# A change to a kernel

A Trainium2 kernel in Tile. Each change is traced through the code before it is run; then its result is given, and at the end why.

## The inputs

From the reference program:

~~~python
D_MODEL = 1024
BATCH = 1
SEQ = 1024
DEPTH = 1
D_ATTN = D_MODEL // 2
HEAD_DIM_A = 64
N_HEADS_A = D_ATTN // HEAD_DIM_A
DILATED_BRANCHES = ((128, 1), (512, 4), (2048, 16))
BAND_BLOCK = 128
D_MLSTM = D_MODEL // 2
N_HEADS_M = 4
HEAD_DIM_M = D_MLSTM // N_HEADS_M
CONV_WIDTH = 4
MLSTM_CHUNK = 128
D_MIX = D_ATTN + D_MLSTM
PROJ_WIDTHS = (D_ATTN, D_ATTN, D_ATTN, D_MLSTM, D_MLSTM, D_MLSTM, N_HEADS_M, N_HEADS_M)
N_EXPERTS = 32
TOP_K = 4
D_EXPERT = D_MODEL
SWIGLU_LIMIT = 7.0
SWIGLU_ALPHA = 1.702
MOE_BLOCK = 128
DEEPNORM_ALPHA = (2 * DEPTH) ** 0.25
DEEPNORM_BETA = (8 * DEPTH) ** -0.25
LN_EPS = 1e-5
RMS_EPS = 1e-6
kernel_name = "hymba_dilated_mlstm_moe_deepnorm"
~~~

The reference program's inputs, by name, type and shape:

~~~text
x: float32 [1, 1024, 1024]
w_in: float32 [1, 1024, 3080]
conv_w: float32 [1, 4, 512]
conv_b: float32 [1, 512]
w_mq: float32 [1, 4, 128, 128]
w_mk: float32 [1, 4, 128, 128]
b_igate: float32 [1, 4]
b_fgate: float32 [1, 4]
mnorm_g: float32 [1, 512]
w_out: float32 [1, 1024, 1024]
ln1_g: float32 [1, 1024]
ln1_b: float32 [1, 1024]
w_router: float32 [1, 1024, 32]
b_router: float32 [1, 32]
w_gate: float32 [1, 32, 1024, 1024]
b_gate: float32 [1, 32, 1024]
w_up: float32 [1, 32, 1024, 1024]
b_up: float32 [1, 32, 1024]
w_down: float32 [1, 32, 1024, 1024]
b_down: float32 [1, 32, 1024]
ln2_g: float32 [1, 1024]
ln2_b: float32 [1, 1024]
~~~

## The kernel

This version passes the check below. Parts that the changes do not touch are left out, as marked.

~~~python
from contextlib import ExitStack
import numpy as np
import concourse.bass as bass
import concourse.tile as tile
from concourse import mybir
from concourse.bass import ds
F32 = mybir.dt.float32
F32R = mybir.dt.float32r
BF = mybir.dt.bfloat16
I32 = mybir.dt.int32
U32 = mybir.dt.uint32
AF = mybir.ActivationFunctionType
OP = mybir.AluOpType
AX = mybir.AxisListType
PSUM = bass.MemoryType.PSUM
DRAM = bass.MemoryType.DRAM
SP = mybir.EngineType.SP
POOL = mybir.EngineType.Pool
S = 1024
D = 1024
NT = S // 128
E = 32
TOPK = 4
ALPHA = 2.0 ** 0.25
LN_EPS = 1e-5
RMS_EPS = 1e-6
NEG = -1.0e30
LIMIT = 7.0
GATE_MAX = float(LIMIT / (1.0 + np.exp(-1.702 * LIMIT)))
C_IG = 3072
FOLDS = {"m": 1, "w": 2, "f": 4}
BLOCKS = [("m", "m")] + [("m", "w")] * 2 + [("m", "f")] * 13 + [("m",)] * 16
CAP = [sum(128 // FOLDS[u] for u in b) for b in BLOCKS]
XC = 1
N_PTS = 3
N_S = 3
N_PT = 2
N_RAW = 12
N_SPLIT = 8
ORDER = [p for i in range(14) for p in (16 + i, i)] + [14, 30, 15, 31]
FIN = ["gg", "vg", "gg", "vv", "vg", "vv", "vv", "vv"]
CONST_COLS = {}
def make_consts():
    p = np.arange(128)[:, None]
    cols = {}
    cols["ident"] = (p == np.arange(128)[None]).astype(np.float32)
    cols["iota_m0"] = np.broadcast_to(1 + np.arange(128)[None], (128, 128))
    cols["iota_m1"] = np.broadcast_to(129 + np.arange(128)[None], (128, 128))
    cols["iota_f"] = np.broadcast_to(129 + np.arange(128)[None] % 32, (128, 128))
    cols["iota_w"] = np.broadcast_to(129 + np.arange(128)[None] % 64, (128, 128))
    cols["upper"] = (p < np.arange(128)[None]).astype(np.float32)
    cols["maskT"] = np.where(p <= np.arange(128)[None], 0.0, NEG)
    cols["iota_e"] = np.broadcast_to(np.arange(E)[None], (128, E))
    cols["revkey"] = np.broadcast_to(E - 1 - np.arange(E)[None], (128, E))
    cols["revcol"] = E - 1 - p % E
    blk = np.arange(128)[None]
    cols["iota_blk"] = np.where(blk // E == p // E, blk % E, -1)
    cols["pcol"] = p
    cols["dum_m"] = 1024 + p
    cols["dum_f"] = 1024 + p % 32
    cols["dum_w"] = 1024 + p % 64
    cols["mul_m"] = np.ones((128, 1))
    cols["mul_f"] = np.full((128, 1), 4)
    cols["mul_w"] = np.full((128, 1), 2)
    cols["add_m"] = np.zeros((128, 1))
    cols["add_f"] = p // 32
    cols["add_w"] = p // 64
    cols["e_col"] = p % E
    cols["one_e"] = np.ones((128, E))
    cols["cap"] = np.broadcast_to(np.array(CAP)[None], (128, E))
    cols["grp"] = np.where(p // 3 == np.arange(128)[None] // 32, 1, 0)
    cols["grw"] = np.where(p // 3 == np.arange(128)[None] // 64, 1, 0)
    cols["odd"] = p % 2
    cols["it32"] = np.broadcast_to(32 * np.arange(E)[None], (128, E))
    off, parts = 0, []
    for k, v in cols.items():
        v = np.asarray(v, np.float32)
        CONST_COLS[k] = (off, v.shape[1])
        off += v.shape[1]
        parts.append(v)
    q = np.arange(128)[:, None]
    c = np.arange(1024)[None]
    d = q + 128 * (7 - c // 128) - c % 128
    cnt = ((d >= 0) & (d <= 128)).astype(int) + ((d >= 0) & (d <= 512) & (d % 4 == 0)) + ((d >= 0) & (d % 16 == 0))
    amask = np.where(cnt > 0, np.log(np.maximum(cnt, 1)), NEG).astype(np.float32)
    rows = np.zeros((4, 2, S), np.float32)
    rows[:, 0] = (np.arange(S) % 128 != 0)
    rows[:, 1] = np.where(np.arange(S) % 128 == 0, NEG, 0.0)
    return np.ascontiguousarray(np.concatenate(parts, 1)), amask, rows
CONSTS, AMASK, GROWS = make_consts()
class Build:
    def __init__(self, nc, tc, I, out):
        self.nc, self.tc, self.I, self.out = nc, tc, I, out
    def split(self, hi, lo, src):
        self.nc.scalar.copy(hi, src)
        self.lastv = self.nc.vector.tensor_tensor(lo, src, hi.bitcast(F32), op=OP.subtract)
    def after(self, later, earlier, kind=mybir.DependencyClass.NoSync):
        self.tc.add_manual_dep(later.ins, earlier.ins.name,
                               mybir.DependencyInfo(kind, mybir.DependencyReason.DATA), reason="order")
    def log_exp_tables(self, last):
        load = self.nc.scalar.preload_act_table_set("natural_log_exp_and_others")
        self.after(load, last)
        return load
    def run(self):
        nc, tc, I = self.nc, self.tc, self.I
        self.dram = tc.alloc_tile_pool(name="dram", bufs=1, space=DRAM)
        self.cp = tc.alloc_tile_pool(name="const", bufs=1)
        cst = self.cp.tile([128, CONSTS.shape[1]], F32, name="cst")
        self.cst = cst
        self.C = {k: cst[:, o:o + n] for k, (o, n) in CONST_COLS.items()}
        self.moe(*self.mixer())
        self.cp.release()
        self.dram.release()
    def mixer(self):
        nc, tc, I, C = self.nc, self.tc, self.I, self.C
        dram = self.dram
        hs = self.hs = dram.tile([1152, D], F32, name="hs")
        acc = self.acc = dram.tile([1152, D], F32, name="acc")
        xcT = dram.tile([512, S], F32, name="xcT")
        vmd = dram.tile([S, 512], F32, name="vmd")
        vad = dram.tile([S, 512], F32, name="vad")
        omg = dram.tile([S, 512], F32, name="omg")
        qd = dram.tile([8, 2, 64, S], F32, name="qd")
        kd = dram.tile([8, 2, 64, S], F32, name="kd")
        mixd = dram.tile([S, D], F32, name="mixd")
        nmd = dram.tile([4, S], F32, name="nmd")
        wid = dram.tile([4, S], F32, name="wid")
        dcd = dram.tile([4, NT], F32, name="dcd")
        bsp = self.bsp = dram.tile([E, 3, 2, D], BF, name="bsp")
        bsf = self.bsf = dram.tile([E, 4, 3, 2, 256], BF, name="bsf")
        ident = C["ident"]
        p0 = tc.alloc_tile_pool(name="mp0", bufs=1, space=PSUM)
        pa = tc.alloc_tile_pool(name="pa", bufs=1, side="right")
        xh = pa.tile([128, 8, S], F32R, name="xh")
        xl = pa.tile([128, 8, S], F32R, name="xl")
        self.pq = tc.alloc_tile_pool(name="pq1", bufs=1, side="right")
        n_raw, n_ch = 3, 4
        def chunk(shape, name):
            n = int(np.prod(shape[1:]))
            pad = [128] + shape[1:-1] + [1040 * shape[-1] // n]
            raw = self.pq.tile(shape, F32, name="wraw", bufs=n_raw, padded_shape=pad)
            hi = self.pq.tile(shape, F32R, name="whi", bufs=n_ch, padded_shape=pad)
            lo = self.pq.tile(shape, F32R, name="wlo", bufs=n_ch, padded_shape=pad)
            return raw, hi, lo
        def ev_tok(dst):
            def f(t, accs):
                e = self.pq.tile([128, 512], F32, name="ev", tag="ev", bufs=4)
                nc.scalar.copy(e, accs[0])
                nc.sync.dma_start(dst[t * 128:(t + 1) * 128, :], e)
            return f
        vacc = [p0.tile([128, 512], F32, name=f"v{t}") for t in range(NT)]
        ch = None
        for k in range(8):
            if k % 2 == 0:
                ch = chunk([128, 2, 512], "v")
            raw, hi, lo = ch
            xr = self.pq.tile([128, S], F32, name="wraw", bufs=3, padded_shape=[128, 1040])
            nc.sync.dma_start(raw[:, k % 2], I["w_in"][k * 128:(k + 1) * 128, 1024:1536])
            for hs_ in ([slice(0, 512), slice(512, S)] if k == 0 else [slice(0, S)]):
                nc.sync.dma_start(xr[:, hs_], I["xT"][k * 128:(k + 1) * 128, hs_])
            if k == 1:
                nc.sync.dma_start(self.cst, I["consts"])
            self.split(hi[:, k % 2], lo[:, k % 2], raw[:, k % 2])
            self.split(xh[:, k, 0:512], xl[:, k, 0:512], xr[:, 0:512])
            self.split(xh[:, k, 512:], xl[:, k, 512:], xr[:, 512:])
            for t in range(NT):
                ts_ = slice(t * 128, (t + 1) * 128)
                for i, (a, b) in enumerate(((xh, hi), (xh, lo), (xl, hi))):
                    nc.tensor.matmul(vacc[t], a[:, k, ts_], b[:, k % 2], start=(k == 0 and i == 0),
                                     stop=(k == 7 and i == 2))
                if k == 7:
                    ev_tok(vad)(t, [vacc[t]])
        p0.release()
        ps = tc.alloc_tile_pool(name="mps", bufs=1, space=PSUM, reuse_waits="tile")
        n_acc = 4
        def load_group(c0, width):
            hi, lo = [], []
            for j in range(4):
                raw, h, l = chunk([128, 2, width], "w")
                nc.sync.dma_start(raw, I["w_in"][j * 256:(j + 1) * 256, c0:c0 + width].rearrange(
                    "(k p) f -> p k f", p=128))
                self.split(h, l, raw)
                hi.append(h)
                lo.append(l)
            return hi, lo
        def s_group(c0, width, evict):
            hi, lo = load_group(c0, width)
            half = width if width <= 512 else width // 2
            nh = width // half
            for t in range(NT):
                accs = [ps.tile([128, half], F32, name="acc", bufs=n_acc, padded_shape=[128, 512])
                        for _ in range(nh)]
                ts_ = slice(t * 128, (t + 1) * 128)
                for k in range(8):
                    wh, wl = hi[k // 2][:, k % 2, :], lo[k // 2][:, k % 2, :]
                    for i, (a, b) in enumerate(((xh, wh), (xh, wl), (xl, wh))):
                        for n in range(nh):
                            nc.tensor.matmul(accs[n], a[:, k, ts_], b[:, n * half:(n + 1) * half],
                                             start=(k == 0 and i == 0), stop=(k == 7 and i == 2))
                evict(t, accs)
        def w_tile(w_at, n, evict):
            a_ = ps.tile([128, 512], F32, name="acc", bufs=n_acc)
            ns = slice(n * 512, (n + 1) * 512)
            for k in range(8):
                wh, wl = w_at(k)
                for i, (w, x) in enumerate(((wh, xh), (wh, xl), (wl, xh))):
                    nc.tensor.matmul(a_, w, x[:, k, ns], start=(k == 0 and i == 0), stop=(k == 7 and i == 2))
            evict(a_)
        def w_group(c0, evict):
            hi, lo = load_group(c0, 512)
            for f in range(4):
                fs = slice(f * 128, (f + 1) * 128)
                for n in range(2):
                    w_tile(lambda k: (hi[k // 2][:, k % 2, fs], lo[k // 2][:, k % 2, fs]), n,
                           lambda a_: evict(f, n, a_))
        pg = tc.alloc_tile_pool(name="pg", bufs=1)
        mg = pg.tile([128, 512], F32, name="mg")
        nc.sync.dma_start(mg, I["mnorm_g"].to_broadcast([128, 512]))
        bg = pg.tile([128, 8], F32, name="bg")
        nc.sync.dma_start(bg, I["b_if"].to_broadcast([128, 8]))
        gtok = pg.tile([128, NT, 8], F32, name="gtok")
        def ev_om(t, accs):
            so = pg.tile([128, 512], F32, name="so", bufs=2)
            nc.scalar.activation(so[:, :260], accs[0], AF.Sigmoid)
            nc.scalar.activation(so[:, 260:], accs[1][:, :252], AF.Sigmoid)
            nc.vector.tensor_tensor(gtok[:, t, :], accs[1][:, 252:260], bg, op=OP.add)
            nc.vector.tensor_tensor(so, so, mg, op=OP.mult)
            nc.sync.dma_start(omg[t * 128:(t + 1) * 128, :], so)
        s_group(2560, 520, ev_om)
        cw = pg.tile([128, 4, 4], F32, name="cw")
        nc.sync.dma_start(cw, I["conv_wT"].rearrange("(f p) j -> p f j", p=128))
        cb = pg.tile([128, 4, 1], F32, name="cb")
        nc.sync.dma_start(cb, I["conv_b"].rearrange("(f p) j -> p f j", p=128))
        xms = {}
        def ev_xm(f, n, a_):
            if n == 0:
                xms[f] = pg.tile([128, 3 + S], F32, name="xm", bufs=2)
                nc.vector.memset(xms[f][:, :3], 0.0)
            xm = xms[f]
            nc.scalar.copy(xm[:, 3 + n * 512:3 + (n + 1) * 512], a_)
            if n == 1:
                y = pg.tile([128, S], F32, name="cy", bufs=2)
# ... lines 243 to 246 left out
                s_ = pg.tile([128, S], F32, name="cs", bufs=1)
# ... lines 248 to 253 left out
        bt = pg.tile([2 * E, D], F32, name="bt")
        nc.sync.dma_start(bt, I["b_gu"].rearrange("e w f -> (e w) f"))
        nc.vector.tensor_scalar(bt, bt, C["odd"][0:2 * E], None, op0=OP.add)
        b3 = pg.tile([2 * E, 3, D], BF, name="b3")
# ... lines 258 to 265 left out
        gr = pg.tile([4, 2, S], F32, name="gr")
        nc.sync.dma_start(gr, I["grows"])
        ip = pg.tile([4, S], F32, name="ip")
        fp = pg.tile([4, S], F32, name="fp")
        for g, dst in ((0, ip), (1, fp)):
            for hf in range(2):
                pt = ps.tile([4, 512], F32, name="m", bufs=1, padded_shape=[128, 512])
# ... lines 273 to 276 left out
        ga = pg.tile([4, S], F32, name="ga")
        gb = pg.tile([4, S], F32, name="gb")
        nc.vector.scalar_tensor_tensor(ga, fp, -1.0, fp, op0=OP.mult, op1=OP.max)
        self.after(nc.scalar.activation(ga, ga, AF.Exp, scale=-1.0), self.tables)
# ... lines 281 to 285 left out
        mm = pg.tile([4, 1 + NT], F32, name="mm")
# ... lines 287 to 292 left out
        st = pg.tile([128, S], F32, name="st")
# ... lines 294 to 298 left out
        dc = pg.tile([4, NT], F32, name="dc")
# ... lines 300 to 308 left out
        colt = self.cp.tile([128, NT, 4, 4], F32, name="colt")
        for hf in range(2):
            pt = ps.tile([128, 4, 4, 32], F32, name="m", bufs=1)
# ... lines 312 to 315 left out
        dcb = self.cp.tile([128, 4, NT], F32, name="dcb")
        nc.sync.dma_start(dcb, dcd[None, :, :].to_broadcast([128, 4, NT]))
        pg.release()
        def qk_proj(j):
# ... lines 320 to 329 left out
            for w, dst, scale in ((0, qd, 0.125), (1, kd, 1.0)):
                for n in range(2):
                    ns = slice(n * 512, (n + 1) * 512)
                    def evict(a_):
                        h_ = self.pq.tile([128, 512], F32R, name="qh", tag="ev", bufs=4)
                        l_ = self.pq.tile([128, 512], F32R, name="ql", tag="ev", bufs=4)
                        nc.scalar.activation(h_, a_, AF.Copy, scale=scale)
                        nc.vector.scalar_tensor_tensor(l_, a_, scale, h_.bitcast(F32), op0=OP.mult, op1=OP.subtract)
                        for h in range(2):
                            nc.sync.dma_start(dst[2 * j + h, 0, :, ns], h_[64 * h:64 * h + 64].bitcast(F32))
                            nc.sync.dma_start(dst[2 * j + h, 1, :, ns], l_[64 * h:64 * h + 64].bitcast(F32))
                    w_tile(lambda k: (hi[k // 4][:, k % 4, w], lo[k // 4][:, k % 4, w]), n, evict)
        po = tc.alloc_tile_pool(name="po", bufs=1, reuse_waits="tile")
        am = po.tile([128, S], F32, name="am")
        nc.sync.dma_start(am, I["amask"])
        def operands(j):
            o = {"v": po.tile([128, NT, 128], F32, name="av", bufs=1)}
            for h in range(2):
                o[h] = [po.tile([128, S], F32R, name=f"a{n}{h}", bufs=1) for n in ("q", "kh", "kl")]
                q, kh, kl = o[h]
                nc.sync.dma_start(q.bitcast(F32), qd[2 * j + h].rearrange("a e t -> (a e) t"))
                for a in range(2):
                    nc.sync.dma_start(kh[64 * a:64 * a + 64].bitcast(F32), kd[2 * j + h, 0])
                    nc.sync.dma_start(kl[64 * a:64 * a + 64].bitcast(F32), kd[2 * j + h, 1])
            nc.sync.dma_start(o["v"], vad[:, j * 128:(j + 1) * 128].rearrange("(j p) e -> p j e", p=128))
            return o
# ... lines 356 to 359 left out
        self.pq = tc.alloc_tile_pool(name="pq2", bufs=1, side="right", reuse_waits="tile")
        n_raw, n_ch = 2, 2
        ps.release()
        ps = tc.alloc_tile_pool(name="aps", bufs=1, space=PSUM, reuse_waits="tile")
        n_acc = 1
        pm = tc.alloc_tile_pool(name="pm", bufs=1, reuse_waits="tile")
        wq = pm.tile([128, 4, 128], F32, name="wq")
        wk = pm.tile([128, 4, 128], F32, name="wk")
        nc.sync.dma_start(wq, I["w_mq"].rearrange("h e f -> e h f"))
        nc.sync.dma_start(wk, I["w_mk"].rearrange("h e f -> e h f"))
        Ct = pm.tile([128, 4, 129], F32, name="Ct")
        maskT = C["maskT"][:, None, :].to_broadcast([128, 4, 128])
        def mlstm(c):
            cs = slice(c * 128, (c + 1) * 128)
            xc = pm.tile([128, 4, 128], F32, name="xc", bufs=XC)
            nc.sync.dma_start(xc, xcT[:, cs].rearrange("(h e) t -> e h t", e=128))
            va = pm.tile([128, 4, 129], F32, name="va", bufs=XC)
            nc.gpsimd.memset(va[:, :, 128:129], 1.0)
            nc.sync.dma_start(va[:, :, 0:128], vmd[cs, :].rearrange("t (h f) -> t h f", h=4))
            og = pm.tile([128, 4, 128], F32, name="og", bufs=1)
            nc.sync.dma_start(og, omg[cs, :].rearrange("t (h f) -> t h f", h=4))
            nm = pm.tile([128, 4, 128], F32, name="nm", bufs=1)
            nc.sync.dma_start(nm, nmd[None, :, cs].to_broadcast([128, 4, 128]))
            mt = lambda: ps.tile([128, 4, 128], F32, name="m", bufs=1)
# ... lines 384 to 386 left out
            qT = pm.tile([128, 4, 128], F32, name="qT")
# ... lines 388 to 391 left out
            kT = pm.tile([128, 4, 128], F32, name="kT")
# ... lines 393 to 396 left out
            kw = pm.tile([128, 4, 128], F32, name="kw")
            nc.vector.tensor_tensor(kw, tp, colt[:, c, 3, :, None].to_broadcast([128, 4, 128]), op=OP.mult)
            nc.gpsimd.tensor_tensor(nm, nm, maskT, op=OP.add)
            w_ = pm.tile([128, 4, 128], F32, name="w")
# ... lines 401 to 406 left out
            if c:
                wi = pm.tile([128, 4, 128], F32, name="wi", bufs=1)
                nc.sync.dma_start(wi, wid[None, :, cs].to_broadcast([128, 4, 128]))
                nc.gpsimd.tensor_tensor(wi, qT, wi, op=OP.mult)
            num = pm.tile([128, 4, 129], F32, name="num")
            for hp in range(2):
                np_ = ps.tile([128, 2, 129], F32, name="m", bufs=1, padded_shape=[128, 2, 256])
# ... lines 414 to 419 left out
            sm = pm.tile([128, 2, 4], F32, name="sm", bufs=2)
# ... lines 421 to 424 left out
            sq = pm.tile([128, 128], F32, name="sq")
            ms = pm.tile([128, 2, 4], F32, name="ms", bufs=2)
# ... lines 427 to 436 left out
            if c < NT - 1:
                for hp in range(2):
                    cp_ = ps.tile([128, 2, 129], F32, name="m", bufs=1, padded_shape=[128, 2, 256])
# ... lines 440 to 447 left out
        pt_ = tc.alloc_tile_pool(name="pt", bufs=1, reuse_waits="tile")
        def scores(o, g):
            P = {}
            rl = pt_.tile([128, 4, 2], F32, name="rl", bufs=3)
            for i in range(4 * g, 4 * g + 4):
                nk = (i + 1) * 128
                off = S - nk
                for h in range(2):
                    q, kh, kl = o[h]
                    p = P[h, i] = pt_.tile([128, nk], F32, name=f"p{i}", bufs=2)
                    mx = pt_.tile([128, 4], F32, name="mx", bufs=4)
                    for n, a in enumerate(range(0, nk, 512)):
                        b = min(nk, a + 512)
                        s_ = ps.tile([128, 512], F32, name="s", bufs=N_S)
# ... lines 462 to 472 left out
        def values(j, o, g, P, rl):
            oT = ps.tile([128, 512], F32, name="pv", bufs=1)
            nk = 4 * g + 4
            for k in range(nk):
# ... lines 477 to 479 left out
                for h in range(2):
                    tp = ps.tile([128, 4, 128], F32, name="pT", bufs=N_PT)
                    for i in range(i0, nk):
                        nc.tensor.transpose(tp[:, i - i0], P[h, i][:, k * 128:(k + 1) * 128], ident)
                    t = pt_.tile([128, 4, 128], F32, name="pTs", bufs=N_PTS)
# ... lines 485 to 493 left out
            os_ = pt_.tile([128, 512], F32, name="os", bufs=1)
            nc.scalar.copy(os_, oT)
            tp = ps.tile([128, 4, 128], F32, name="pT", bufs=N_PT)
            for i in range(4):
                nc.tensor.transpose(tp[:, i], os_[:, i * 128:(i + 1) * 128], ident)
            ao = pt_.tile([128, 4, 2, 64], F32, name="ao", bufs=1)
# ... lines 500 to 519 left out
        pw = tc.alloc_tile_pool(name="pw", bufs=1, side="right", reuse_waits="tile")
        woh = pw.tile([128, 8, D], F32R, name="woh")
        wol = pw.tile([128, 8, D], F32R, name="wol")
        for k in range(8):
            raw = pw.tile([128, D], F32, name="woraw", bufs=2)
            nc.sync.dma_start(raw, I["w_out"][k * 128:(k + 1) * 128, :])
            self.split(woh[:, k, :], wol[:, k, :], raw)
        px = tc.alloc_tile_pool(name="px", bufs=1, side="right", reuse_waits="tile")
# ... lines 528 to 530 left out
        px2 = tc.alloc_tile_pool(name="px2", bufs=1, side="right", reuse_waits="tile")
        self.pk = tc.alloc_tile_pool(name="pk", bufs=1, reuse_waits="tile")
        self.ph = tc.alloc_tile_pool(name="ph", bufs=1, reuse_waits="tile")
        pc = tc.alloc_tile_pool(name="pc", bufs=1, reuse_waits="tile")
        tiles = []
        def load_tile(t):
            ts_ = slice(t * 128, (t + 1) * 128)
            mx = px.tile([128, D], F32, name="mixt", bufs=2)
            nc.sync.dma_start(mx, mixd[ts_, :])
            xt = px.tile([128, D], F32, name="xt", bufs=2)
            nc.sync.dma_start(xt, I["x"][ts_, :])
            tiles.append((mx, xt))
        load_tile(0)
        wr = pc.tile([128, 8, E], F32, name="wr")
        nc.sync.dma_start(wr, I["w_router"].rearrange("(k p) e -> p k e", p=128))
        br = pc.tile([128, E], F32, name="br")
        nc.sync.dma_start(br, I["b_router"].to_broadcast([128, E]))
        g1 = pc.tile([128, D], F32, name="g1")
        b1 = pc.tile([128, D], F32, name="b1")
        nc.sync.dma_start(g1, I["ln1_g"].to_broadcast([128, D]))
        nc.sync.dma_start(b1, I["ln1_b"].to_broadcast([128, D]))
        bdr = pc.tile([128, D], F32, name="bdr")
# ... lines 553 to 555 left out
        bdh = self.bdh = self.ph.tile([128, D], F32R, name="bdh")
        bdl = self.bdl = self.ph.tile([128, D], F32R, name="bdl")
        self.split(bdh, bdl, bdr)
        self.route_init()
        zr = pc.tile([128, D], F32, name="zr")
# ... lines 561 to 564 left out
        def mixed(t):
            if t:
                load_tile(t)
            mh = px.tile([128, 8, 128], F32R, name="mh", bufs=2)
            ml = px2.tile([128, 8, 128], F32R, name="ml", bufs=2)
            for g in range(2):
                tp = ps.tile([128, 4, 128], F32, name="s", bufs=N_S)
                for j in range(4):
                    nc.tensor.transpose(tp[:, j], tiles[t][0][:, (4 * g + j) * 128:(4 * g + j + 1) * 128], ident)
                self.split(mh[:, 4 * g:4 * g + 4], ml[:, 4 * g:4 * g + 4], tp)
            mT[t] = mh, ml
        def project(t, n):
            if n == 0:
                zs[t] = px2.tile([128, D], F32, name="z", bufs=2)
            mh, ml = mT[t]
            ns = slice(n * 512, (n + 1) * 512)
            a_ = ps.tile([128, 512], F32, name=("acc", "s")[n], bufs=(n_acc, N_S)[n])
            for k in range(8):
                for i, (a, b) in enumerate(((mh, woh), (mh, wol), (ml, woh))):
                    nc.tensor.matmul(a_, a[:, k], b[:, k, ns], start=(k == 0 and i == 0),
                                     stop=(k == 7 and i == 2))
            nc.vector.scalar_tensor_tensor(zs[t][:, ns], tiles[t][1][:, ns], ALPHA, a_, op0=OP.mult, op1=OP.add)
        def norm(t):
            z = zs[t]
            st = pc.tile([128, 2, 6], F32, name="ln_st", bufs=2)
            mv = pc.tile([128, 4], F32, name="ln_mv", bufs=2)
# ... lines 591 to 595 left out
            def centred():
                for ns in halves:
                    nc.vector.scalar_tensor_tensor(z[:, ns], z[:, ns], mv[:, 0:1], g1[:, ns],
                                                   op0=OP.subtract, op1=OP.mult)
            self.rsqrt(mv[:, 2:3], mv[:, 1:2], pc, [128, 1], between=centred)
            hh = self.ph.tile([128, D], F32, name="hh", bufs=3)
# ... lines 602 to 605 left out
        def route(t):
            hT = pc.tile([128, 8, 128], F32, name="hT", bufs=2)
            for g in range(2):
                tp = ps.tile([128, 4, 128], F32, name="pT", bufs=N_PT)
# ... lines 610 to 612 left out
            lp = ps.tile([128, E], F32, name="pv", bufs=1, padded_shape=[128, 512])
            for k in range(8):
                nc.tensor.matmul(lp, hT[:, k], wr[:, k], start=k == 0, stop=k == 7)
            lg = pc.tile([128, E], F32, name="lg", bufs=2)
# ... lines 617 to 636 left out
        def rest():
            self.residual(NT - 1, hl[NT - 1], self.ph, ps, True)
            self.ph.release()
            self.pd = tc.alloc_tile_pool(name="pd", bufs=1, reuse_waits="tile")
        return ps, rest
    def rsqrt(self, out, v, pool, shape, tables=None, between=lambda: None):
        nc = self.nc
        a = pool.tile(shape, F32, name="rs_a", bufs=2)
        b = pool.tile(shape, F32, name="rs_b", bufs=2)
# ... lines 646 to 654 left out
    def moe(self, ps, rest):
        nc, tc = self.nc, self.tc
        self.pr = tc.alloc_tile_pool(name="pr", bufs=1, side="right", reuse_waits="tile")
        pe = tc.alloc_tile_pool(name="pe", bufs=1, side="right", reuse_waits="tile")
        ps = self.experts(pe, ps, rest)
        self.spill(pe, ps)
        self.pd.release()
        pe.release()
        self.pr.release()
        self.finish()
        self.pk.release()
        ps.release()
    def route_init(self):
        nc, C, pk, ph = self.nc, self.C, self.pk, self.ph
        up = self.up = pk.tile([128, 128], BF, name="up")
        nc.vector.tensor_copy(up, C["upper"])
        ones = self.ones = pk.tile([128, 128], BF, name="ones")
        nc.vector.memset(ones, 1.0)
        self.grp = pk.tile([12, 128], BF, name="grp")
        nc.vector.tensor_copy(self.grp, C["grp"][0:12])
        self.grw = pk.tile([6, 128], BF, name="grw")
        nc.vector.tensor_copy(self.grw, C["grw"][0:6])
        self.grT = ph.tile([128, S], F32R, name="grT")
        self.cm = ph.tile([128, NT + 1, E], BF, name="cm")
        nc.vector.memset(self.cm[:, 0], 0.0)
        aux = self.aux = pk.tile([128, NT, E, 6], BF, name="aux")
# ... lines 681 to 684 left out
    def route_tile(self, t, lg, pool, ps):
        nc, C, cm = self.nc, self.C, self.cm
        mx = pool.tile([128, 8], F32, name="r_mx", bufs=2)
        ix = pool.tile([128, 8], U32, name="r_ix", bufs=2)
        nc.vector.max(mx, lg)
        nc.vector.max_index(ix, mx, lg)
        ixf = pool.tile([128, TOPK], F32, name="r_ixf", bufs=2)
        nc.vector.tensor_copy(ixf, ix[:, 0:TOPK])
        oh = pool.tile([128, TOPK, E], F32, name="r_oh", bufs=2)
        nc.vector.tensor_tensor(oh, C["iota_e"][:, None, :].to_broadcast([128, TOPK, E]),
                                ixf[:, :, None].to_broadcast([128, TOPK, E]), op=OP.is_equal)
        mb = pool.tile([128, E], BF, name="r_mb", bufs=2)
        with nc.allow_low_precision("zeros and ones"):
            nc.vector.tensor_reduce(mb, oh.rearrange("p k e -> p e k"), axis=AX.X, op=OP.add)
        rk = ps.tile([128, E], F32, name="pv", bufs=1, padded_shape=[128, 512])
# ... lines 700 to 702 left out
        gr = pool.tile([128, 4, E], F32, name="r_gr", bufs=2)
        nm = pool.tile([128, 3], F32, name="r_nm", bufs=2)
        nc.vector.tensor_scalar(nm[:, 0:1], mx[:, 0:1], -1.0, None, op0=OP.mult)
        g4 = pool.tile([128, TOPK], F32, name="r_g4", bufs=2)
# ... lines 707 to 710 left out
        gp = pool.tile([128, E], F32, name="r_gp", bufs=2)
        nc.vector.tensor_reduce(gp, oh.rearrange("p k e -> p e k"), axis=AX.X, op=OP.add)
        gb = pool.tile([128, 3, E], BF, name="r_gb", bufs=2)
# ... lines 714 to 719 left out
        tp = ps.tile([128, 128], F32, name="m", bufs=1, padded_shape=[128, 512])
        nc.tensor.transpose(tp, gr.rearrange("p a e -> p (a e)"), C["ident"])
        nc.scalar.copy(self.grT[:, t * 128:(t + 1) * 128], tp)
    def route_end(self, pool, ps):
        nc, C, pk = self.nc, self.C, self.pk
        c8 = pool.tile([128, 4, E], BF, name="r_c8")
        nc.vector.tensor_copy(c8, self.cm[:, NT:NT + 1].to_broadcast([128, 4, E]))
        cn = ps.tile([128, E + 1], F32, name="pv", bufs=1, padded_shape=[128, 512])
        nc.tensor.matmul(cn[:, 0:E], self.ones, c8[:, 0], start=True, stop=True)
        nc.tensor.matmul(cn[:, E:], c8.rearrange("p a e -> p (a e)"), self.ones[:, 0:1], start=True, stop=True)
        cnt = pool.tile([128, E + 1], F32, name="r_cnt")
        nc.vector.tensor_copy(cnt, cn)
        key = pool.tile([128, E + 2], F32, name="r_key")
        nc.vector.scalar_tensor_tensor(key[:, 0:E], cnt[:, 0:E], float(E), C["revkey"], op0=OP.mult, op1=OP.add)
        nc.vector.scalar_tensor_tensor(key[:, E:E + 1], cnt[:, E:], float(E), C["revcol"], op0=OP.mult, op1=OP.add)
        big = pool.tile([128, E], F32, name="r_big")
        nc.vector.scalar_tensor_tensor(big, key[:, 0:E], key[:, E:E + 1], C["one_e"], op0=OP.is_gt, op1=OP.mult,
                                       accum_out=key[:, E + 1:])
        P = pool.tile([128, 128], F32R, name="r_P")
        nc.vector.tensor_scalar(P, C["iota_blk"], key[:, E + 1:], None, op0=OP.is_equal)
        P32 = P[0:E, 0:E].bitcast(F32)
        ep = ps.tile([1, E], F32, name="acc", bufs=1, padded_shape=[128, 512])
        nc.tensor.matmul(ep, C["e_col"][0:E], P32, start=True, stop=True)
        self.eid = pk.tile([1, E], I32, name="eid")
        nc.vector.tensor_copy(self.eid, ep)
        pp = [ps.tile([128, 4, 128], F32, name="s", bufs=N_S) for _ in range(2)]
        for t in range(NT):
            nc.tensor.matmul(pp[t // 4][:, t % 4], self.grT[:, t * 128:(t + 1) * 128], P, start=True, stop=True)
        rkp = self.rkp = pk.tile([128, NT, E], F32, name="rkp")
# ... lines 749 to 753 left out
        cc = pool.tile([E, 2, 128], F32, name="r_cc")
        nc.gpsimd.tensor_copy(cc[:, 0], cnt[0:E, E:].to_broadcast([E, 128]))
        nc.gpsimd.tensor_copy(cc[:, 1], C["e_col"][0:E].to_broadcast([E, 128]))
        cp_ = ps.tile([128, 2, E], F32, name="m", bufs=1, padded_shape=[128, 16, E])
        for i in range(2):
            nc.tensor.matmul(cp_[:, i], cc[:, i], P32, start=True, stop=True)
        self.cid = pk.tile([128, 2, E], F32, name="cid")
        nc.scalar.copy(self.cid, cp_)
    def residual(self, t, h, pool, ps, last=False):
        nc = self.nc
        ai = pool.tile([128, D], F32, name="ai", bufs=2)
        g = self.grT[:, t * 128:(t + 1) * 128]
        for n in range(2):
            ns = slice(n * 512, (n + 1) * 512)
            a_ = ps.tile([128, 512], F32, name=("m", "pv")[n], bufs=1)
# ... lines 769 to 779 left out
    def block(self, pool, kind, name, bufs):
        width = D // FOLDS[kind]
        return pool.tile([128, 256 if kind == "f" else D], F32, name=name + ("f" if kind == "f" else "m"),
                         bufs=bufs)[:, 0:width]
    def swiglu_gate(self, pe, kind, src):
        nc = self.nc
        t = self.block(pe, kind, "s", 1 if kind == "f" else 2)
        o = 0
        for a in src:
            nc.scalar.activation(t[:, o:o + a.shape[-1]], a, AF.Gelu_apprx_sigmoid)
            o += a.shape[-1]
        return t
    def swiglu_up(self, pe, kind, src, t):
        nc = self.nc
        h = self.block(pe, kind, "u", 2)
        o = 0
        for a in src:
            sl = slice(o, o + a.shape[-1])
            o = sl.stop
            nc.vector.tensor_scalar(h[:, sl], a, 1.0 - LIMIT, 1.0 + LIMIT, op0=OP.max, op1=OP.min)
            self.last = nc.vector.scalar_tensor_tensor(h[:, sl], t[:, sl], GATE_MAX, h[:, sl], op0=OP.min, op1=OP.mult)
        return h
    def slots(self, pe, ps, aux, rkp, p, blocks, name):
        nc, C = self.nc, self.C
        nu = len(blocks)
        lp = ps.tile([128, nu, 6], F32, name=name, bufs=2, padded_shape=[128, 64, 8])
        for u, kind in enumerate(blocks):
            io = C[f"iota_m{u}" if kind == "m" else "iota_" + kind]
            sl = pe.tile([128, NT, 128], BF, name="sel", bufs=2)
            nc.vector.tensor_tensor(sl, io[:, None, :].to_broadcast([128, NT, 128]),
                                    rkp[:, :, p:p + 1].to_broadcast([128, NT, 128]), op=OP.is_equal)
            for t in range(NT):
                nc.tensor.matmul(lp[:, u], sl[:, t], aux[:, t, p], start=t == 0, stop=t == NT - 1)
        return self.slot_cols(pe, lp, blocks)
    def slot_cols(self, pe, lp, blocks):
        nc, C = self.nc, self.C
        l = pe.tile([128, 2, 8], F32, name="lst", bufs=4)
        idx = pe.tile([128, 2], I32, name="idx", bufs=6)
        gate = pe.tile([128, 2], F32, name="gate", bufs=6)
# ... lines 819 to 828 left out
    def rows(self, d, kind):
        return d.rearrange("r (c f) -> (r c) f", c=FOLDS[kind])
    def gather(self, pe, idx, u, kind):
        xg = self.block(pe, kind, "x", 2)
        self.gathered = self.nc.gpsimd.indirect_dma_start(xg, None, self.rows(self.hs, kind),
                                                          bass.IndirectOffsetOnAxis(ap=idx[:, u:u + 1], axis=0))
        return xg
    def scatter(self, idx, u, kind, y):
        self.nc.gpsimd.indirect_dma_start(self.rows(self.acc, kind),
                                          bass.IndirectOffsetOnAxis(ap=idx[:, u:u + 1], axis=0), y, None,
                                          compute_op=OP.add)
    def flip(self, pe, ps, kind, x, name, tag="tr"):
        nc, ident = self.nc, self.C["ident"]
        n = 8 // FOLDS[kind]
        if kind != "m":
            if kind == "f":
                t = pe.tile([128, 2, 128], F32, name=name + "f", bufs=2)
            else:
                t = pe.tile([128, 8, 128], F32R, name=name + "h", bufs=2 if name == "x" else 1)[:, 0:4].bitcast(F32)
            def fill():
                tp = ps.tile([128, n, 128], F32, name=tag, bufs=2, padded_shape=[128, 4, 128])
                for j in range(n):
                    nc.tensor.transpose(tp[:, j], x[:, j * 128:(j + 1) * 128], ident)
                nc.scalar.copy(t, tp)
            return t, [fill]
        nb = 2 if name == "x" else 1
        hi = pe.tile([128, 8, 128], F32R, name=name + "h", bufs=nb)
        lo = pe.tile([128, 8, 128], F32R, name=name + "l", bufs=nb)
        def fill(g):
            tp = ps.tile([128, 4, 128], F32, name=tag, bufs=2)
            for j in range(4):
                nc.tensor.transpose(tp[:, j], x[:, (4 * g + j) * 128:(4 * g + j + 1) * 128], ident)
            self.split(hi[:, 4 * g:4 * g + 4], lo[:, 4 * g:4 * g + 4], tp)
        return (hi, lo), [lambda: fill(0), lambda: fill(1)]
    def load_chunk(self, w, v, c, queue):
        raws = []
        for k in range(4 * c, 4 * c + 4):
            raw = self.pr.tile([128, D], F32, name="raw", bufs=N_RAW)
            queue.dma_start(raw, w[ds(v, 1), k * 128:(k + 1) * 128, :].rearrange("e p f -> p (e f)"))
            raws.append(raw)
        return raws
    def split_chunk(self, pe, raws, between=()):
        his, los = [], []
        for raw in raws:
            hi = pe.tile([128, D], F32R, name="whi", bufs=N_SPLIT)
            lo = pe.tile([128, D], F32R, name="wlo", bufs=N_SPLIT)
            self.split(hi, lo, raw)
            his.append(hi)
            los.append(lo)
            if between:
                between.pop(0)()
        return raws, his, los
    def product(self, x, outs, chunk, c, first):
        nc = self.nc
        _, hi, lo = chunk
        for k in range(4):
            kk = 4 * c + k
            for i, (a, b) in enumerate(((x[0], hi), (x[0], lo), (x[1], hi))):
                for n in range(2):
                    nc.tensor.matmul(outs[n], a[:, kk], b[k][:, n * 512:(n + 1) * 512],
                                     start=first and kk == 0 and i == 0, stop=kk == 7 and i == 2)
    def product_folded(self, kind, x, out, raws, first):
        nc = self.nc
        n, m, w = 8 // FOLDS[kind], 128 // FOLDS[kind], D // FOLDS[kind]
        for kk, raw in enumerate(raws):
            for g in range(FOLDS[kind]):
                nc.tensor.matmul(out[m * g:m * g + m], x[:, kk % n, (kk // n) * m:(kk // n) * m + m],
                                 raw[:, g * w:(g + 1) * w], start=first and kk == 0, stop=kk == 7,
                                 skip_group_check=True)
    def bias_pair(self, outs, brow, w):
        for n in range(2):
            self.nc.tensor.matmul(outs[n], self.ones[32 * n:32 * n + 3], brow[32 * n:32 * n + 3, w], start=True,
                                  stop=False)
    def bias_half(self, pe, out, v, w):
        brow = pe.tile([6, 512], BF, name="browf", bufs=1)
        for n in range(2):
            self.nc.sync.dma_start(brow[3 * n:3 * n + 3], self.bsp[ds(v, 1), :, w, n * 512:(n + 1) * 512].rearrange(
                "e j f -> (e j) f"))
        self.nc.tensor.matmul(out, self.grw, brow, start=True, stop=False, skip_group_check=True)
    def fold_bias(self, pe, fold, v):
        nc = self.nc
        brow = pe.tile([12, 2, 256], BF, name="browf", bufs=1)
        nc.sync.dma_start(brow, self.bsf[ds(v, 1)].rearrange("e g j w f -> (e g j) w f"))
        nc.tensor.matmul(fold.rearrange("p w f -> p (w f)"), self.grp, brow.rearrange("p w f -> p (w f)"),
                         start=True, stop=False, skip_group_check=True)
    def experts(self, pe, ps, rest):
# ... lines 915 to 919 left out
        mm = lambda: [ps.tile([128, 512], F32, name="mm", bufs=4) for _ in range(2)]
        fold = lambda: ps.tile([128, 2, 256], F32, name="fold", bufs=2)
        half = lambda: [fold().rearrange("p w f -> p (w f)")]
        def prep(i, name="tr"):
            p = ORDER[i]
            ev[i] = nc.values_load(eid[0:1, p:p + 1], engines=[SP, POOL] if i == 0 else [SP], min_val=0, max_val=E - 1)
            sl[i] = self.slots(pe, ps, aux, rkp, p, blocks[i], name)
            xg[i] = [self.gather(pe, sl[i][0], u, k) for u, k in enumerate(blocks[i])]
        def flips(i, src, dst, name, tag="tr"):
            todo = []
            dst[i] = []
            for u, k in enumerate(blocks[i]):
                t, steps = self.flip(pe if name == "x" else self.pd, ps, k, src[i][u], name, tag)
                dst[i].append(t)
                todo += steps
            return todo
        def folded(i):
            return [(u, k) for u, k in enumerate(blocks[i]) if k != "m"]
        def gate_up(i, w, c):
            if w == 0 and c == 0:
                pr[i] = {}
                self.brow = pe.tile([35, 2, 512], BF, name="brow", bufs=1)
# ... lines 942 to 965 left out
        def act_gate(i):
            gt[i] = [self.swiglu_gate(self.pd, k, pr[i][0, u]) for u, k in enumerate(blocks[i])]
        def act_up(i):
            hd[i] = [self.swiglu_up(self.pd, k, pr[i][1, u], gt[i][u]) for u, k in enumerate(blocks[i])]
        def down(i, c):
            if c == 0:
                pd_[i] = [{"m": mm, "w": half, "f": lambda: [fold()[:, 0]]}[k]() for k in blocks[i]]
            ch = self.split_chunk(pe, load(i, 2, c, nc.sync))
            if c:
                for u, k in folded(i):
                    self.product_folded(k, hT[i][u], pd_[i][u][0], held.pop() + ch[0], True)
            elif folded(i):
                held.append(ch[0])
            for u, k in enumerate(blocks[i]):
                if k == "m":
                    self.product(hT[i][u], pd_[i][u], ch, c, True)
        def put(i):
            idx, gate = sl[i]
            for u, k in enumerate(blocks[i]):
                y = self.block(self.pd, k, "y", 1)
                o = 0
                for a in pd_[i][u]:
                    nc.scalar.activation(y[:, o:o + a.shape[-1]], a, AF.Copy, scale=gate[:, u:u + 1])
                    o += a.shape[-1]
                self.scatter(idx, u, k, y)
        def do(todo, n):
            for _ in range(min(n, len(todo))):
                todo.pop(0)()
        def load(i, w, c, queue):
            return self.load_chunk(I[("w_gate", "w_up", "w_down")[w]], ev[i], c, queue)
# ... lines 996 to 1008 left out
        ps = tc.alloc_tile_pool(name="eps", bufs=1, space=PSUM, reuse_waits="tile")
        for i in range(n_pos + 1):
# ... lines 1011 to 1020 left out
            if i == n_pos - 1:
                self.gb = self.pk.tile([128, 2, D], F32, name="gb")
# ... lines 1023 to 1044 left out
    def spill(self, pe, ps):
        nc, tc, I, C = self.nc, self.tc, self.I, self.C
        aux, rkp, cntb, eid_f = self.aux, self.rkp, self.cid[:, 0], self.cid[:, 1]
        px = tc.alloc_tile_pool(name="px", bufs=1, reuse_waits="tile")
        with tc.issue_after(self.last.ins):
            over = px.tile([128, E], F32, name="over")
            nc.vector.tensor_tensor(over, cntb, C["cap"], op=OP.subtract)
            cmp_ = self.pr.tile([128, D], F32, name="raw", bufs=N_RAW).rearrange("p (a b) -> p a b", a=E)
            nc.vector.tensor_tensor(cmp_, over[:, :, None].to_broadcast([128, E, E]),
                                    C["it32"][:, None, :].to_broadcast([128, E, E]), op=OP.is_gt)
            num = px.tile([128, E], F32, name="xnum")
            nc.vector.tensor_reduce(num, cmp_, axis=AX.X, op=OP.add)
            one = px.tile([128, E], F32, name="xone")
            nc.vector.memset(one, 1.0)
            end = px.tile([128, E], F32, name="xend")
            nc.vector.tensor_tensor_scan(end, one, num, 0.0, op0=OP.mult, op1=OP.add)
            beg = px.tile([128, E], F32, name="xbeg")
            nc.vector.tensor_tensor(beg, end, num, op=OP.subtract)
            cb = px.tile([128, E], F32, name="xcb")
            nc.vector.scalar_tensor_tensor(cb, beg, -32.0, C["cap"], op0=OP.mult, op1=OP.add)
            it = px.tile([128, 1], F32, name="xit")
            nc.vector.memset(it, 0.0)
            ni = px.tile([1, 1], I32, name="xni")
            nc.vector.tensor_copy(ni, end[0:1, E - 1:E])
        n = nc.values_load(ni[0:1, 0:1], min_val=0, max_val=160)
        with tc.For_i(0, n):
            oh = px.tile([128, E], F32, name="xoh")
            sc = px.tile([128, E], F32, name="xsc")
# ... lines 1073 to 1075 left out
            b = px.tile([128, 2], F32, name="xb")
# ... lines 1077 to 1081 left out
            ei = px.tile([1, 1], I32, name="xei")
            nc.vector.tensor_copy(ei, b[0:1, 1:2])
            v = nc.values_load(ei[0:1, 0:1], engines=[SP], min_val=0, max_val=E - 1)
            r3 = px.tile([128, NT, E], F32, name="xr3")
            rc = px.tile([128, NT], F32, name="xrc")
# ... lines 1087 to 1089 left out
            ax = px.tile([128, NT, 6], BF, name="xax")
            for j in range(6):
                nc.vector.tensor_tensor(r3, aux[:, :, :, j], oh[:, None, :].to_broadcast([128, NT, E]), op=OP.mult)
                af = px.tile([128, NT], F32, name="xaf", bufs=2)
                nc.vector.tensor_reduce(af, r3, axis=AX.X, op=OP.add)
                nc.vector.tensor_copy(ax[:, :, j], af)
            sl = pe.tile([128, NT, 128], BF, name="sel", bufs=2)
            nc.vector.tensor_tensor(sl, C["iota_f"][:, None, :].to_broadcast([128, NT, 128]),
                                    rc[:, :, None].to_broadcast([128, NT, 128]), op=OP.is_equal)
            lp = ps.tile([128, 1, 6], F32, name="tr", bufs=2, padded_shape=[128, 64, 8])
# ... lines 1100 to 1104 left out
            def matrix(w):
                return self.load_chunk(w, v, 0, nc.sync) + self.load_chunk(w, v, 1, nc.sync)
            fold = ps.tile([128, 2, 256], F32, name="fold", bufs=2)
# ... lines 1108 to 1113 left out
            yp = ps.tile([128, 2, 256], F32, name="fold", bufs=2)[:, 0]
# ... lines 1115 to 1120 left out
    def finish(self):
        nc, tc, I = self.nc, self.tc, self.I
        pf = tc.alloc_tile_pool(name="pf", bufs=1, reuse_waits="tile")
        one = pf.tile([1, 1], F32, name="f_one")
# ... lines 1125 to 1127 left out
        for t in range(0, NT, 2):
            st = pf.tile([128, 2, 2, 6], F32, name="f_st", bufs=4)
            mv = pf.tile([128, 2, 4], F32, name="f_mv", bufs=4)
            for j in range(2):
                z = pf.tile([128, D], F32, name="fz", bufs=8)
# ... lines 1133 to 1148 left out
_INS = ["x", "xT", "w_in", "conv_wT", "conv_b", "w_mq", "w_mk", "b_if", "mnorm_g", "w_out", "ln1_g", "ln1_b",
# ... lines 1150 to 1172 left out
def kernel(**inputs):
# ... lines 1174 to 1177 left out
    for name, a in layout(inputs).items():
        arrays["in_" + name] = a
        aps[name] = nc.dram_tensor("in_" + name, a.shape, mybir.dt.from_np(a.dtype), kind="ExternalInput").ap()
    out = nc.dram_tensor("out", (S, D), F32, kind="ExternalOutput").ap()
# ... lines 1182 to 1186 left out
~~~

## The check

Each version is built for the chip and then run in the instruction-level simulator with its race detector on. The run must end, and the outputs must be finite and agree with the reference within bounds. A version can fail by a data race, a semaphore race, a deadlock, NaN or inf, wrong values, a read of memory that it has not written, or a refusal by the build. The simulator fills memory that was never written with NaN and refuses most reads of bytes that still belong to an earlier tile. Tile gives a tile its slot at its first write; tiles of one tag take their slots in the order in which the code first writes them, while other ready work may be reordered; a deadlock over slots is found when the kernel is built.

## Change 1, to the kernel above

~~~diff
--- before.py
+++ after.py
@@ -35,7 +35,7 @@
 N_PTS = 3
 N_S = 3
 N_PT = 2
-N_RAW = 12
+N_RAW = 14
 N_SPLIT = 8
 ORDER = [p for i in range(14) for p in (16 + i, i)] + [14, 30, 15, 31]
 FIN = ["gg", "vg", "gg", "vv", "vg", "vv", "vv", "vv"]
~~~

### Trace

1. One hunk: `N_RAW = 12` becomes `N_RAW = 14`. It touches only tag "raw" of pool `self.pr`, in `load_chunk` (`self.pr.tile([128, D], F32, name="raw", bufs=N_RAW)`) and for `cmp_` in `spill`. No index, shape, PSUM bank or semaphore line changes.

2. Growth: one slot is 1024 x 4 = 4096 bytes per partition, so "raw" goes from 49152 to 57344 bytes, 8192 more. Could the rotation itself break? A chunk takes 4 slots. With 14, if the slots were taken strictly in turn, chunks would take slots 0-3, 4-7, 8-11, then 12, 13, 0, 1. Each raw is a separate tile with its own name in `raws`, so a chunk that straddles the wrap is indexed correctly. `held` keeps at most a chunk's raws longer, and two extra slots only loosen slot waits. Ordering is closed by per-tile tracking on `raw` in `self.split(hi, lo, raw)` and `product_folded`.

3. Space is the remaining question. Which pools live together? `moe` opens `pr` and `pe`; `rest` releases `self.ph` and opens `self.pd`; `spill` opens its `px` before `self.pd.release()`. So const, pk, pr, pe, pd and spill's px coexist. Usable space is 224 KiB less 16 KiB of DMA scratch, about 208 KiB or 212992 bytes, as the Trainium skill's SBUF page gives it.

4. const: columns are 7 x 128 = 896, iota_e and revkey 64, revcol 1, iota_blk 128, pcol 1, nine dum/mul/add, e_col 1, one_e and cap 64, grp and grw 256, odd 1, it32 32: 1453 columns, 5812 bytes, padded to 5824. `colt` 512, `dcb` 128. Sum 6464.

5. pk: up, ones, grp, grw 4 x 256 = 1024; aux 8 x 32 x 6 x 2 = 3072; eid 128; rkp 1024; cid 256; gb 2 x 1024 x 4 = 8192. Sum 13696. `gb` is created at `i == n_pos - 1`, before `spill`, and pk is released only after `finish`.

6. pe: sel 2 x 2048 = 4096; lst 256; idx 192; gate 192; "xm" 2 x 4096 = 8192; "xf" 2 x 1024 = 2048 (the folded flip of name "x" uses that same tag); "xh" and "xl" 2 x 4096 each = 16384; "whi" and "wlo" with `N_SPLIT = 8`, 32768 each = 65536; brow 2 x 512 x 2 = 2048; browf 1024. Sum 99968, without anything in the omitted lines of `slot_cols`.

7. pd: "sm" 8192, "sf" 1024; "um" 8192, "uf" 2048; the hidden flip's hi and lo 4096 each plus its folded tile 2 x 1024 = 10240; "ym" 4096, "yf" 1024. Sum 34816. The name passed for the hidden flip is in an omitted line of `experts`; a shared tag with "uf" cannot be excluded, though `flips` puts it in `self.pd` with these shapes.

8. Up to here: 6464 + 13696 + 57344 + 99968 + 34816 = 212288, only 704 bytes under 212992.

9. spill's px: over, xnum, xone, xend, xbeg, xcb, xoh, xsc are 8 x 128 = 1024; xr3 8 x 32 x 4 = 1024; xit, xni, xb, xei, xrc at 32 each = 160; xax 96; xaf 2 x 32 = 64. Sum 2368.

10. Total with px: 214656, which is 1664 bytes over 212992. With 12 slots the same sum is 206464, 6528 bytes under, which agrees with the earlier version fitting. Unseen tiles can only add. Can any large piece be absent at this moment? `self.pd.release()`, `pe.release()` and `self.pr.release()` all follow `self.spill(pe, ps)`, so none has been returned. Left and right sides share the same bytes and meet in the middle; no reuse is available between live pools.

11. The earlier phase with `ph` instead of pd: grT, bdh, bdl 12288, cm 576, hh 12288, ai 8192 give 33344, a little below pd, so that phase is not the first tight one on the printed lines.

12. Rotation and ordering are sound, but the live pools exceed a partition when spill's px is placed. This is independent of any schedule and would precede a run. The margin is small and the limit is stated approximately, which leaves some doubt. The forecast is a refusal by the build for lack of SBUF space.

Verdict before the run: the build refuses it (chance of passing: 9 in 100).

### Result

The version was refused by the build.

~~~text
ValueError: Not enough space for pool "px" with 2.3125 kb per partition, max_allocated=0 in MemoryType.SB. There was 0.53125 kb per partition left
  Pool allocated at kernel.py:1048
  line 1183, in kernel: Build(nc, tc, aps, out).run()
  line 112, in run: self.cp.release()
~~~

## Trying a fix

Step 10 already found this: `N_RAW = 14` overfills a partition when `px` at line 1048 is placed. The message asks 2.3125 kb (2368 bytes, step 9's sum) and reports 0.53125 kb (544 bytes) left, so 1824 bytes are missing. Halving "sel" supplies 2048 and keeps all fourteen slots.

~~~diff
--- before.py
+++ after.py
@@ -806,5 +806,5 @@
         for u, kind in enumerate(blocks):
             io = C[f"iota_m{u}" if kind == "m" else "iota_" + kind]
-            sl = pe.tile([128, NT, 128], BF, name="sel", bufs=2)
+            sl = pe.tile([128, NT, 128], BF, name="sel", bufs=1)
             nc.vector.tensor_tensor(sl, io[:, None, :].to_broadcast([128, NT, 128]),
                                     rkp[:, :, p:p + 1].to_broadcast([128, NT, 128]), op=OP.is_equal)
@@ -1094,5 +1094,5 @@
                 nc.vector.tensor_reduce(af, r3, axis=AX.X, op=OP.add)
                 nc.vector.tensor_copy(ax[:, :, j], af)
-            sl = pe.tile([128, NT, 128], BF, name="sel", bufs=2)
+            sl = pe.tile([128, NT, 128], BF, name="sel", bufs=1)
             nc.vector.tensor_tensor(sl, C["iota_f"][:, None, :].to_broadcast([128, NT, 128]),
                                     rc[:, :, None].to_broadcast([128, NT, 128]), op=OP.is_equal)
~~~

The pool `pe` shrinks by 2048 bytes, so 2592 remain for the 2368 that `px` needs, a margin of 224. With one slot, each comparison into "sel" waits for the matmuls that read the previous one; in `slots` these stand before the next first write, so no circular slot wait follows from the printed code. The remaining risks are a left-out use of "sel" and a different order of ready work in the schedule. Chance of passing: 86 in 100.

The patched version passed the check.

The run confirms that the pools now fit with all fourteen "raw" slots, and the check, race detector included, passes; the version was not run on a chip. The patch cures the fault. It gives up an overlap: a comparison can no longer fill one "sel" tile while matmuls still read the one before. Both hunks ran together, so neither is proven alone. The 224 bytes of margin are arithmetic, which no message reports.

## Why change 1 failed

The rule is that live pools must fit in a partition together. The build enforces it, and the size, about 208 KiB usable, is given on the Trainium skill's SBUF page. With 12 slots, 8192 bytes more were free, and that room protected the `px` line in `spill` before the change.

On a chip. The build refuses this version, so no program exists and nothing reaches a chip.

The trace in hindsight. The forecast was right. Steps 9 and 10 decided it and hold: the sum for `px` is exact, and the pools are live together.

Step 8 counted 704 bytes free on printed tiles only, against 544 reported. The 160 bytes between likely lie in the limit, which step 12 called approximate. Steps 6 and 7 themselves left open what the left-out lines hold for `slot_cols` and for the hidden flip's name. The result settles step 12's doubt about the approximate limit in favour of the refusal. Step 2's finding that the rotation is sound could not be tested by the refused build; the patched version ran it at 14 slots and passed.

To carry over. When a slot count of a tag with large tiles is raised, add up in bytes every pool live at each pool allocation made before that tag's pool is released, small late pools such as `px` in `spill` included, against about 208 KiB per partition.
